# A change to a kernel

A Trainium2 kernel in raw Bass. Each change is traced through the code before it is run; then its result is given, and at the end why.

## The inputs

From the reference program:

~~~python
D_MODEL = 2048
BATCH = 1
SEQ = 256
DEPTH = 2
N_MIXERS = 2
N_RET_LAYERS = (DEPTH + 1) // 2
N_GDN_LAYERS = DEPTH // 2
N_MEM = 256
MIX_WIDTH = 2 * D_MODEL
TOK_WIDTH = 3 * MIX_WIDTH // 4
MEM_WIDTH = MIX_WIDTH - TOK_WIDTH
QK_HEAD_DIM = 128
N_QK_HEADS = TOK_WIDTH // 256
QK_WIDTH = N_QK_HEADS * QK_HEAD_DIM
RET_V_HEAD_DIM = TOK_WIDTH // N_QK_HEADS
GDN_V_HEAD_DIM = 128
N_GDN_V_HEADS = TOK_WIDTH // GDN_V_HEAD_DIM
GDN_GQA = N_GDN_V_HEADS // N_QK_HEADS
MEM_HEADS = 4
MEM_HEAD_DIM = MEM_WIDTH // MEM_HEADS
CONV_WIDTH = 4
CHUNK = 64
ROPE_BASE = 10000.0
CONV_CH = 2 * QK_WIDTH + TOK_WIDTH
RET_COLS = CONV_CH + MEM_WIDTH + MIX_WIDTH
GDN_COLS = RET_COLS + 2 * N_GDN_V_HEADS
DEEPNORM_ALPHA = (2.0 * DEPTH) ** 0.25
DEEPNORM_BETA = (8.0 * DEPTH) ** -0.25
LN_EPS = 1e-5
NORM_EPS = 1e-6
DEPTH_2 = 1
MIX_WIDTH_2 = D_MODEL
POOL_WIDTH = MIX_WIDTH_2 // 2
POOL_WINDOWS = (2, 4, 8, 16)
POOL_GROUP = POOL_WIDTH // len(POOL_WINDOWS)
HGRN_HEAD_DIM = 128
def setup_inputs(seed=0):
    out = dict(first_inputs(seed))
    for name, value in second_inputs(seed + 1).items():
        if name != "x":
            out[name + "_2"] = value
    return out
def setup_inputs(seed=0):
    import zlib
    import numpy as np
    out = dict(_drawn_inputs(seed))
    spreads = {}
    factors = {'ret_norm_g': 8.0,
     'gdn_norm_g': 21.652,
     'pool_b_2': 5.017,
     'mem': 3.738,
     'w_mem_kv': 3.703}
    for name, (base, spread) in spreads.items():
        noise = np.random.default_rng([zlib.crc32(name.encode()), seed]).standard_normal(out[name].shape)
        drawn = base * np.exp(spread * noise) if base else spread * noise
        out[name] = jnp.asarray(drawn.astype(out[name].dtype))
    for name, factor in factors.items():
        out[name] = (out[name] * factor).astype(out[name].dtype)
    return out
~~~

## The kernel

This version passes the check below. Parts that the changes do not touch are left out, as marked.

~~~python
import math
from contextlib import ExitStack
import numpy as np
import concourse.bass as bass
from concourse import mybir
P = 128
SEQ, D = 256, 2048
TT = SEQ // P
MIX = 2 * D
TOK = 3 * MIX // 4
MEMW = MIX - TOK
QKW = TOK // 2
CONV = 2 * QKW + TOK
NVH = TOK // P
COL = 512
KB = 4
# ... lines 17 to 19 left out
BR = GROUPS + MGROUPS
# ... lines 21 to 26 left out
LEVELS = [2 ** i for i in range(7)]
# ... lines 28 to 33 left out
C_ID, C_TRI, C_SAME, C_OWN, C_LV = 0, P, 2 * P, 3 * P, 4 * P
SQ = 8
# ... lines 36 to 53 left out
        size, at = LEVELS[n], C_PAIR + pair_columns(n)
# ... lines 55 to 60 left out
        at = C_DEC + h * 2 * P
# ... lines 62 to 65 left out
        at = C_POOL + n * 3 * P
# ... lines 67 to 72 left out
PHASES = [
# ... lines 74 to 76 left out
    ("ret", GROUPS, [["o0"], ["o1"], ["s0", "ba"], ["s1", "bb"]]),
    ("att0", MGROUPS, [["ba"], ["bb"], ["s0", "o0"], ["s1", "o1"]]),
    ("mem1", 1, turned_fills()),
    ("kv1", 1, [[], [], [], []]),
# ... lines 81 to 90 stand in the diff
    ("hgrn", 2, [
        ["fa", "ga", "d0"] + [f"l{s}" for s in LEVELS[0::2]] + ["o0"],
        ["fb", "gb", "d1"] + [f"l{s}" for s in LEVELS[1::2]] + ["o1"],
        ["ka", "qa", "x", "ba"], ["kb", "qb", "tb", "bb"]]),
    ("pool", 2, [["da"], ["db"], ["ya"], ["yb"]]),
    ("h3", 1, turned_fills()),
    ("mlp", FFG, [["ba"], ["bb"], [], []]),
]
def fill(phase, step, g=0):
    for bank in range(4):
        before = 0
        for name, rounds, steps in PHASES:
            if name == phase and step in steps[bank]:
                return bank, g * len(steps[bank]) + (before + steps[bank].index(step) + 1)
            before += rounds * len(steps[bank])
    raise KeyError((phase, step))
# ... lines 107 to 112 left out
U_GDN = U_KV1 + 4
# ... lines 114 to 121 left out
W_GDN = W_KV1 + 4
# ... lines 123 to 125 left out
B_L1, B_HG, B_MLP = BR, 2 * BR, 2 * BR + 4
def build(nc, x_in, mem_in, pos_in, w_ret, ret_g, w_gdn, conv_w, a_log, dt_bias, gdn_g, w_kv, w_out,
# ... lines 128 to 132 left out
    with ExitStack() as ctx:
# ... lines 134 to 157 left out
        cv, sq = sb("cv", 1024), sb("sq", 1024)
        kn, vn, st = sb("kn", COL), sb("vn", COL), sb("st", COL)
# ... lines 160 to 165 left out
        ident, tri, same = (cst[:, c:c + P] for c in (C_ID, C_TRI, C_SAME))
        own, place = cst[:, C_OWN:C_OWN + P // SQ], cst[:, C_OWN + P // SQ:C_OWN + P // SQ + SQ]
        near, inv = sb("near", 8 * SQ), sb("inv", 8 * SQ)
        s_inv, s_low, s_val, s_state, s_eps, s_root, s_out, s_tail = (
            scales[:, a:b] for a, b in ((0, 4), (4, 12), (12, 20), (20, 24), (24, 28), (28, 32), (32, 40), (40, 44)))
# ... lines 171 to 175 left out
        accs = [psum(f"acc{p}") for p in range(2)]
        banks = [psum(f"bank{p}") for p in range(2)]
# ... lines 178 to 184 left out
        filled = [sem(f"filled{b}") for b in range(4)]
        emptied = [sem(f"emptied{b}") for b in range(4)]
# ... lines 187 to 213 left out
            "tail_ready": "tile 0's new values with their decays",
# ... lines 215 to 269 left out
            def wide(m, w, col):
                for j in range(4):
                    load(m, j,
                         (lambda v: v[:, 0:2, :], w[COL * j:COL * j + 256, ds(col, COL)]),
                         (lambda v: v[:, 2:4, :], w[COL * j + 256:COL * j + COL, ds(col, COL)]))
# ... lines 275 to 321 left out
            def layer(m, w, wo):
                wide_qk(m, w, 0)
                wide(m + 1, w, 2 * QKW)
                wide(m + 2, w, CONV + MEMW)
                with sp.Fori(1, GROUPS) as g:
                    at = 4 * g + (m - 1)
                    wide_qk(at, w, g)
                    wide(at + 1, w, 2 * QKW + COL * g)
                    wide(at + 2, w, CONV + MEMW + COL * g)
                    tall(at + 3, wo, COL * (g - 1))
                m += 3 + 4 * (GROUPS - 1)
                for g in range(MGROUPS):
                    wide(m, w, CONV + COL * g)
                    wide(m + 1, w, CONV + MEMW + TOK + COL * g)
                    m += 2
                for b in range(MGROUPS + 1):
                    tall(m + b, wo, COL * (GROUPS - 1 + b))
# ... lines 339 to 375 left out
        def _(pe):
# ... lines 377 to 425 left out
            def wide(m, pair, taken, added, between=None):
                if not (isinstance(taken, int) and taken == 0):
                    pe.wait_ge(wide_taken, 2 * taken)
                if not (isinstance(added, int) and added <= 0):
                    pe.wait_ge(out_added, 2 * added)
                for j in range(4):
                    sub(m, j, a_hi, a_lo, 4 * j, pair, j == 0, j == 3, between)
            def in_place(phase, step, g=0):
                b, n = fill(phase, step, g)
                pe.wait_ge(emptied[b], n)
# ... lines 436 to 454 left out
            def take(phase, step, g=0):
                b, n = fill(phase, step, g)
                if not (isinstance(n, int) and n == 1):
                    pe.wait_ge(emptied[b], n - 1)
                return bank[b], filled[b]
# ... lines 460 to 489 left out
                def between(q):
                    if q in (0, 1, 3):
                        turn_chunk((1, 2, None, 3)[q])
                    if more:
                        more(q)
# ... lines 495 to 531 left out
            def gdn_gates_turned():
# ... lines 533 to 537 left out
                tr.then_inc(done, 1)
# ... lines 539 to 548 left out
            def gdn_keys(g):
                pe.wait_ge(s["silu_done"], 3 * g + 1)
# ... lines 551 to 553 left out
                for h in range(2):
                    at = COL + h * SEQ
                    tr = pe.transpose(dst[:, h * P:(h + 1) * P], cv[:, at:at + P], ident)
                tr.then_inc(done, 1)
            def pairs(step, g, off):
                dst, done = take("gdn", step, g)
                for t in range(TT):
                    for h in range(2):
                        at = h * SEQ + t * P
                        mm = pe.matmul(dst[:, (2 * t + h) * P:(2 * t + h + 1) * P], cv[:, COL + at:COL + at + P],
                                       cv[:, off + at:off + at + P], start=True, stop=True)
                mm.then_inc(done, 1)
            def gdn_queries(g):
                pe.wait_ge(s["squared"], 2 * g + 2)
                dst, done = take("gdn", "ss", g)
                for n, off in enumerate((COL, 0)):
                    for t in range(TT):
                        for h in range(2):
                            at = off + h * SEQ + t * P
                            c = 4 * n + 2 * t + h
                            mm = pe.matmul(dst[:, c:c + 1], sq[:, at:at + P], ones[:, 0:1], start=True, stop=True)
                mm.then_inc(done, 1)
# ... lines 576 to 579 left out
            def gdn_level_p(g, n):
# ... lines 581 to 587 left out
                for hh in range(4):
# ... lines 589 to 591 left out
                    mm = pe.matmul(dst[:, hh * P:(hh + 1) * P], merged(n)[:, hh * P:(hh + 1) * P], right, start=True, stop=True)
                mm.then_inc(done, 1)
            def gdn_level_n(g, n):
                size = LEVELS[n]
                in_place("gdn", f"p{size}", g)
                dst, done = take("gdn", f"n{size}", g)
                for hh in range(4):
# ... lines 599 to 601 left out
                    mm = pe.matmul(dst[:, hh * P:(hh + 1) * P], pi[:, hh * P:(hh + 1) * P], right, start=True, stop=True)
                mm.then_inc(done, 1)
# ... lines 604 to 623 stand in the diff
                    in_place("gdn", "kn", g)
                    dst, done = take("gdn", "st", g)
                    for h in range(2):
                        mm = pe.matmul(dst[:, h * SEQ:(h + 1) * SEQ], kn[:, h * P:(h + 1) * P], xi[:, h * SEQ:(h + 1) * SEQ],
                                       start=True, stop=True)
                    mm.then_inc(done, 1)
                    in_place("gdn", "vn0", g)
# ... lines 631 to 644 stand in the diff
                if n == 4:
                    in_place("gdn", "vn1", g)
                    per_head("o1", g, lambda hh: head(1, dt_, hh), vn)
            def att_scores(phase, g):
                pe.wait_ge(s["att_q_turned"], n_att(phase) + g + 1)
                for t in range(TT):
                    dst, done = take(phase, f"s{t}", g)
                    for h in range(2):
                        for k in range(2):
                            c = 2 * h + k
                            mm = pe.matmul(dst[:, h * SEQ:(h + 1) * SEQ], cv[:, c * SEQ + t * P:c * SEQ + (t + 1) * P],
                                           mk[:, (4 * g + c) * SEQ:(4 * g + c + 1) * SEQ], start=k == 0, stop=k == 1)
                    mm.then_inc(done, 1)
            def n_att(phase):
                return 0 if phase == "att0" else MGROUPS
            def att_out(phase, g):
                pe.wait_ge(s["att_p_turned"], n_att(phase) + g + 1)
                for t in range(TT):
                    dst, done = take(phase, f"o{t}", g)
                    for h in range(2):
                        for k in range(2):
                            at = h * COL + k * SEQ + t * P
                            v = k * 1024 + g * COL + h * SEQ
# ... lines 668 to 694 stand in the diff
                body(0, 0, True)
                body(1, 1)
# ... lines 697 to 722 left out
            def gdn_steps(g, q):
# ... lines 724 to 727 left out
                if q == 17:
                    pe.wait_ge(s["silu_done"], 3 * g + 2)
                    pairs("qk", g, 0)
# ... lines 731 to 733 left out
                    gdn_base(g)
                if q in (23, 25, 27, 29):
# ... lines 736 to 743 stand in the diff
                pe.wait_ge(wide_taken, 2 * (W_HG + 4 * g + 1 + n))
                turn_natural("hgrn", (("fa", "fb"), ("qa", "qb"))[n], g, (n0, n1)[n])
            def hgrn_diagonal(g):
                in_place("hgrn", "qa", g)
                in_place("hgrn", "qb", g)
                pe.wait_ge(s["ksc_ready"], g + 1)
                for t in range(TT):
                    dst, done = take("hgrn", f"d{t}", g)
                    for hh in range(4):
                        at = hh * SEQ + t * P
                        mm = pe.matmul(dst[:, hh * P:(hh + 1) * P], lw[:, at:at + P], cv[:, at:at + P], start=True, stop=True)
                    mm.then_inc(done, 1)
            def hgrn_level(g, n):
                pe.wait_ge(s["lev_ready"], 8 * g + n + 1)
                ks, qs = (xi, ui)[n % 2], dn[:, (n % 2) * COL:(n % 2 + 1) * COL]
                dst, done = take("hgrn", "x" if n == 7 else f"l{LEVELS[n]}", g)
                for hh in range(4):
                    c = slice(hh * P, (hh + 1) * P)
                    left = ks[:, hh * SEQ:hh * SEQ + P] if n == 7 else ks[:, c]
                    mm = pe.matmul(dst[:, c], left, qs[:, c], start=True, stop=True)
                mm.then_inc(done, 1)
            def hgrn_turn_back(g):
                in_place("hgrn", "l64", g)
                dst, done = take("hgrn", "tb", g)
                for hh in range(4):
                    at = (2 * hh + 1) * P
                    tr = pe.transpose(dst[:, hh * P:(hh + 1) * P], dt_[:, at:at + P], ident)
                tr.then_inc(done, 1)
            def hgrn_out(g):
# ... lines 773 to 775 left out
                for t in range(TT):
                    dst, done = take("hgrn", f"o{t}", g)
                    for hh in range(4):
# ... lines 779 to 782 left out
                        mm = pe.matmul(to, own, (vn, st)[t][:, at:at + P], start=t == 0, stop=True)
                    mm.then_inc(done, 1)
            def pool_bands(g):
# ... lines 786 to 788 left out
                for n, step in enumerate(("da", "db")):
                    dst, done = take("pool", step, g)
                    band = big[:, 2048 + (2 * g + n) * 384:2048 + (2 * g + n + 1) * 384]
                    for k in range(2):
# ... lines 793 to 795 left out
                        mm = pe.matmul(dst[:, k * SEQ + P:(k + 1) * SEQ], src[:, COL + c:COL + c + P], band[:, 2 * P:384],
                                       start=False, stop=True)
                    mm.then_inc(done, 1)
            def pool_maps(g):
                in_place("pool", "da", g)
                in_place("pool", "db", g)
                for n, step in enumerate(("ya", "yb")):
                    dst, done = take("pool", step, g)
                    for c in range(2):
                        for k in range(2):
                            at = 4096 + ((2 * g + n) * 2 + k) * SEQ + c * P
                            mm = pe.matmul(dst[:, c * SEQ:(c + 1) * SEQ], big[:, at:at + P],
                                           cv[:, (2 * n + k) * SEQ:(2 * n + k + 1) * SEQ], start=k == 0, stop=k == 1)
                    mm.then_inc(done, 1)
            def turn_columns(q):
                if q == 5:
                    pe.wait_ge(s["rows_loaded"], 16 * N_LOADS)
                    for r, rows in enumerate((N_ROWS, 96, 96)):
                        tr = pe.transpose(acc[1][0][:, r * P:r * P + rows], zs[0:rows, r * P:(r + 1) * P], ident[0:rows, 0:rows])
                    tr.then_inc(s["cols_turned"], 1)
# ... lines 816 to 829 left out
            kv_units("kv1", U_KV1, W_KV1, 4 * B_L1, lambda q: turn_mem("mem1", 1, 3) if q == 1 else None, "mem1", 2,
                     lambda c: turn_x("x1", x_sb, 1, c))
            def gate_steps(q):
                if q == 0:
                    in_place("x1", "f6")
                    in_place("x1", "f7")
                    gdn_gates()
                if q == 1:
# ... lines 838 to 847 stand in the diff
                    hgrn_level(g, (q - 8) // 2)
# ... lines 849 to 854 left out
            def beside(n):
                def between(q):
                    for g in range(2):
                        hgrn_steps(g, 8 * (n - 2 - 4 * g) + q)
# ... lines 859 to 894 left out
        def _(act):
# ... lines 896 to 932 left out
            def full(phase, step, g=0):
                b, n = fill(phase, step, g)
                act.wait_ge(filled[b], n)
# ... lines 936 to 1003 left out
            def root(n, dst, src, count, scale):
                act.wait_ge(s["stats"], n)
# ... lines 1006 to 1026 stand in the diff
                            z_out(phase, g, at + 2, pair)
                        steps(g, 24 + q, at, pair)
                    if first:
                        unit(at, first_steps, 2)
# ... lines 1031 to 1038 stand in the diff
                        unit(at + 2, in_z)
                        unit(at + 3, in_out)
# ... lines 1041 to 1051 left out
                def weights(g):
                    if g:
                        act.wait_ge(s["att_p_turned"], n_att(att) + g)
                    for t in range(TT):
                        bk, done = full(att, f"s{t}", g)
                        act.wait_ge(s["mneg"], 2 * (n_att(att) + g) + t + 1)
# ... lines 1058 to 1097 left out
            def is_first(g):
                return isinstance(g, int) and g == 0
            def z_out(phase, g, m, pair):
                if not is_first(g):
                    b, n = fill(phase, "ba", g - 1)
                    act.wait_ge(filled[b], n)
                wide_out(m, pair, ACT.Silu, tiles(zs))
            def ret_steps(g, n, at, pair):
                if n == 10:
                    if not is_first(g):
                        b, c = fill("ret", "s1", g - 1)
                        act.wait_ge(emptied[b], c)
                    decays(g)
                if n == 18:
                    if not is_first(g):
                        b, c = fill("ret", "o1", g - 1)
                        act.wait_ge(filled[b], c)
# ... lines 1115 to 1119 left out
            def first_tap(dst, tile, step, g):
                b, n = fill("gdn", step, g)
                act.wait_ge(filled[b], n)
# ... lines 1123 to 1127 left out
            def silu(buf, n, g):
                c = slice(n * COL, (n + 1) * COL)
                act.activation(buf[:, c], buf[:, c], ACT.Silu).then_inc(s["silu_done"], 1)
# ... lines 1131 to 1145 left out
            def gdn_steps(g, n, at, pair):
                if n == (8 if is_first(g) else 0):
                    if is_first(g):
                        act.wait_ge(s["sums_stored"], 16)
                    else:
# ... lines 1151 to 1157 stand in the diff
                    act.wait_ge(s["rows_here"], 16 * g + 16)
                    for t in range(TT):
                        for hh in range(4):
                            c = slice(t * COL + hh * P, t * COL + (hh + 1) * P)
                            at_g = TT * NVH + t * NVH + hh
                            bias = gates[:, at_g:at_g + 1] if is_first(g) else gates[:, ds(4 * g + at_g, 1)]
# ... lines 1164 to 1166 left out
                if n == 13:
                    act.wait_ge(s["taps_ready"], g + 1)
                    if not is_first(g):
                        b, c = fill("gdn", "qs", g - 1)
                        act.wait_ge(filled[b], c)
                    first_tap(cv, 2, "k", g).then_inc(s["conv_begun"], 1)
                    first_tap(cv, 0, "q", g).then_inc(s["conv_begun"], 1)
                if n == 15:
                    for i, step in ((1, "k"), (0, "q")):
                        b, c = fill("gdn", step, g)
                        act.wait_ge(emptied[b], c)
                        silu(cv, i, g)
                        act.wait_ge(s["silu_done"], 3 * g + 2 - i)
                        c = slice(i * COL, (i + 1) * COL)
                        act.activation(sq[:, c], cv[:, c], ACT.Square).then_inc(s["squared"], 1)
                if n == 17:
                    copy_out("gdn", "kn", g, kn[:, 0:2 * P], lambda b: b[:, 0:2 * P])
                if n == 18:
                    b, c = fill("gdn", "ss", g)
                    act.wait_ge(filled[b], c)
                    act.activation(s_root, bank[b][:, 0:4], ACT.Sqrt, bias=eps_sb[:, 1:2]).then_inc(s["key_root"], 1)
                if n == 18:
                    if not is_first(g):
                        b, c = fill("gdn", "o1", g - 1)
                        act.wait_ge(filled[b], c)
                    wide_out(at + 1, 1 - pair, ACT.Copy, tiles(n1), taken=W_GDN + 3 * g + 1)
                if n == 21:
                    first_tap(sq, 4, "va", g).then_inc(s["conv_begun"], 1)
                    first_tap(sq, 6, "vb", g).then_inc(s["conv_begun"], 1)
# ... lines 1196 to 1203 left out
                if n == 24:
                    for i, step in enumerate(("va", "vb")):
# ... lines 1206 to 1213 stand in the diff
                        to = t * COL + hh * P
                        op = act.activation(n1[:, to:to + P], b[:, hh * P:(hh + 1) * P], ACT.Copy,
                                            scale=s_val[:, 4 * t + hh:4 * t + hh + 1])
                    op.then_inc(done, 1)
                if n == 36:
                    b, done = full("gdn", "vn0", g)
# ... lines 1220 to 1230 left out
                if n == 41:
                    act.wait_ge(s["norms_arg"], g + 1)
                    act.activation(s_out, s_out, ACT.Sqrt).then_inc(s["out_root"], 1)
                if n == 42:
                    act.wait_ge(s["norms_ready"], g + 1)
# ... lines 1236 to 1335 left out
            act.activation(zs[0:n48, 0:SEQ], b[0:n48, 0:SEQ], ACT.Copy).then_inc(emptied[fill("gates", "abt")[0]], 1)
            def gate_steps(q):
# ... lines 1338 to 1348 left out
            def gate_sums(q):
# ... lines 1350 to 1355 left out
                act.activation(sq[0:n48, 0:P], b[0:n48, 0:P], ACT.Copy).then_inc(done, 1)
                act.wait_ge(done, fill("gates", "turned")[1])
# ... lines 1358 to 1364 stand in the diff
            layer_norm(1)
            turned_unit(U_HG, "h2", U_ATT1 + 7, C_MP)
            def hgrn_steps(g, q):
# ... lines 1368 to 1370 left out
                if q == -6:
                    if g == 0:
                        act.wait_ge(s["inverse_rms"], 1)
# ... lines 1374 to 1387 stand in the diff
                        act.activation(bank[to][:, :], dn[:, n * COL:(n + 1) * COL], ACT.Ln).then_inc(filled[to], 1)
                if q == 7 + g:
                    for n, step in enumerate(("qa", "qb")):
                        copy_out("hgrn", step, g, cv[:, n * COL:(n + 1) * COL])
                if q == 10:
                    wide_out(u + 2, 0, ACT.Copy, lambda t: (vn, st)[t][:, :], 0)
                if q == 18:
                    wide_out(u + 3, 1, ACT.Sigmoid, tiles(zs), 0)
                for n in range(8):
                    if q == (8 + 2 * n if n else 9):
# ... lines 1398 to 1400 left out
                        else:
                            for step in ("qa", "qb"):
                                b, c = fill("hgrn", step, g)
                                act.wait_ge(emptied[b], c)
                        act.activation(banks[1][:, :], (sq, br)[n % 2][:, :], ACT.Exp).then_inc(s["lev_exp"], 1)
# ... lines 1406 to 1409 left out
            def beside(n):
                def between(q):
                    for g in range(2):
                        hgrn_steps(g, 8 * (n - 2 - 4 * g) + q)
                return between
            def pool_parts(g):
                act.wait_ge(s["pool_mapped"], g + 1)
                act.activation(a_hi[:, g * KB * SEQ:(g + 1) * KB * SEQ], (sq, br)[g][:, :], ACT.Copy).then_inc(s["pool_hi"], 1)
# ... lines 1418 to 1420 left out
            def in_o0(q):
# ... lines 1422 to 1424 left out
                if q == 6:
                    b, c = fill("hgrn", "o1", 1)
                    act.wait_ge(filled[b], c)
# ... lines 1428 to 1435 left out
            def in_o1(q):
                if q == 2:
                    wide_out(U_P0 + 2, 1, ACT.Copy, tiles(n1), 0)
                if q == 5:
                    b, c = fill("pool", "yb", 0)
                    act.wait_ge(filled[b], c)
# ... lines 1442 to 1455 left out
            def relu_out(g, pair):
                if not (isinstance(g, int) and g == 0):
                    b, n = fill("mlp", "bb", g - 1)
                    act.wait_ge(filled[b], n)
# ... lines 1460 to 1486 left out
        def _(dve):
# ... lines 1488 to 1494 left out
            def turned(phase, step, g):
                b, n = fill(phase, step, g)
                dve.wait_ge(filled[b], n)
            def copied(phase, step, g=0):
                b, n = fill(phase, step, g)
                dve.wait_ge(emptied[b], n)
            def a_part(f, phase, count, scale=None):
                b, done = full(phase, f"f{f}")
                dve.wait_ge(a_hi_in, 8 * count + f + 1)
# ... lines 1504 to 1541 left out
            def squares(buf, order):
                return buf.rearrange(f"p ({order} c) -> p b t c", t=TT, b=KB)
# ... lines 1544 to 1553 left out
            def turn_out(phase, g, src, rows=range(4), steps=("ba", "bb")):
                (a, na), (b, nb) = (fill(phase, step, g) for step in steps)
                dst = banks[a // 2][:, :]
                for i in rows:
                    if i == 0:
                        for bk, n in ((a, na), (b, nb)):
                            if not (isinstance(n, int) and n == 1):
                                dve.wait_ge(emptied[bk], n - 1)
                    if i < 3:
                        turn_rows(dst, src, i)
                    else:
# ... lines 1565 to 1570 stand in the diff
                        dve.wait_ge(s["first_tile"], early)
                    else:
# ... lines 1573 to 1582 left out
            def ret_rotate(g, at, pair, first):
# ... lines 1584 to 1604 left out
                turn(lw, cv[:, :]).then_inc(s["qk_turned"], 1)
# ... lines 1606 to 1632 left out
            def ret_end(g, i):
# ... lines 1634 to 1646 left out
                turn_out("ret", g, br)
                b_parts("ret", g, i, ret_scale)
            def ret_scale(k):
# ... lines 1650 to 1656 stand in the diff
                        if tap == 2:
                            dve.wait_ge(s["conv_begun"], begun + i)
                        b, done = full("gdn", step, g)
                        for k in range(2):
                            at, tile = 64 + 8 * tap + first + k, (first + k) % 4
                            y = dst[:, tile * SEQ + shift:(tile + 1) * SEQ]
                            last = stt(out=y, in0=b[:, k * SEQ:(k + 1) * SEQ - shift], scalar=small[:, at:at + 1], in1=y,
                                       op0=MUL, op1=ADD)
                        if not tap:
# ... lines 1666 to 1673 stand in the diff
                    dve.tensor_copy(taps[:, :, 0:2], src[:, :, ds(2 * g, 2)])
                    dve.tensor_copy(taps[:, :, 2:4], src[:, :, ds(2 * g + 12, 2)])
                    last = dve.tensor_copy(taps[:, :, 4:8], src[:, :, ds(4 * g + 24, 4)])
                last.then_inc(s["taps_ready"], 1)
            def gdn_decay(g):
                dve.wait_ge(s["decay_ready"], g + 1)
                tt(by(dt_[:, :], 8), by(dn[:, :], 8), spread(tri, 8), MUL)
            rows = by(inv[:, :], 8)
            own_square = own.unsqueeze(1).unsqueeze(3).to_broadcast([P, 8, P // SQ, SQ])
            def gdn_lower(g):
                ss, ss_done = full("gdn", "ss", g)
                dve.wait_ge(s["key_root"], g + 1)
                dve.reciprocal(s_inv, s_root)
                ts(s_eps, ss[:, 4:8], EPS / QSCALE ** 2, EPS * EPS / QSCALE ** 2, MUL, ADD).then_inc(ss_done, 1)
# ... lines 1688 to 1702 left out
                kk, kk_done = full("gdn", "kk", g)
# ... lines 1704 to 1709 left out
                wide = by(pi[:, :], 8).rearrange("p m (b j) -> p m b j", j=SQ)
# ... lines 1711 to 1720 left out
            def gdn_base(g):
# ... lines 1722 to 1740 left out
                qk, qk_done = full("gdn", "qk", g)
# ... lines 1742 to 1746 left out
            def gdn_mid(g, adds):
                gdn_lower(g)
                dve.tensor_copy(rows, spread(place, 8))
                conv(sq, g, 4 * g + 3, (("va", 4), ("vb", 6)))
                gdn_base(g)
                for n in range(3, 7):
# ... lines 1753 to 1766 stand in the diff
                               in1=per(1, n1, hh), op0=MUL, op1=ADD)
                last.then_inc(done, 1)
            def gdn_sum(g):
                a, a_done = full("gdn", "qs", g)
                tt(by(xi[:, 0:COL], 4), by(a[:, :], 4), small[:, 28:32].unsqueeze(2).to_broadcast([P, 4, P]), MUL).then_inc(a_done, 1)
                dve.drain()
                b, _ = full("gdn", "o1", g)
                tt(b[:, :], b[:, :], xi[:, 0:COL], ADD)
# ... lines 1775 to 1785 stand in the diff
                dve.drain()
                dve.tensor_reduce(small[:, 218:226], by(tmp[:, :], 8), AX.X, ADD).then_inc(s["stats"], 1)
                between()
                dve.wait_ge(s["root_ready"], n + 1)
                dve.reciprocal(small[:, 234:242], small[:, 226:234])
# ... lines 1791 to 1823 left out
            def att_q(n, g, m, w):
                dve.wait_ge(sub_used, 8 * (m + 2 * g) + 8)
                dve.wait_ge(wide_taken, 2 * (w + 2 * g))
                turn(cv, accs[0][:, :]).then_inc(wide_taken, 2)
# ... lines 1828 to 1852 left out
            def ret_layer_body(g, at, pair, first=False):
                if not first:
# ... lines 1855 to 1877 stand in the diff
            def gdn_end(g, i, between):
                gdn_sum(g)
                gdn_out(g)
                between()
# ... lines 1882 to 1886 left out
            def layer(m, w, b0, body, end, att, n_att, beside=lambda j: None):
                body(0, m, 0, True)
                body(1, m + 3, 1)
                with dve.Fori(0, (GROUPS - 2) // 2) as r:
                    for g, pair in ((2 * r + 2, 0), (2 * r + 3, 1)):
                        body(g, 4 * g + (m - 1), pair)
                m += 3 + 4 * (GROUPS - 1)
                w += 3 * GROUPS
                b = b0 + GROUPS
                end(GROUPS - 1, b - 1, lambda: att_q(n_att, 0, m, w))
                att_largest(att, 0)
                att_weights(att, 0)
                att_gate(att, 0, w)
                turn_out(att, 0, br)
                att_q(n_att, 1, m, w)
                att_largest(att, 1)
                att_weights(att, 1)
                b_parts(att, 0, b, held=8)
                m += 4
                add(m, 0, 0, x_sb)
                add(m, 1, 0, x_sb)
                att_gate(att, 1, w)
                add(m, 2, 0, x_sb)
                turn_out(att, 1, br, (0, 1))
                add(m, 3, 0, x_sb)
                turn_out(att, 1, br, (2, 3))
                add(m + 1, 0, 0, x_sb)
                b_parts(att, 1, b + 1, held=12)
                for j in range(1, 4):
                    add(m + 1, j, 0, x_sb)
                m += 2
                def column_stats(j, tiles):
                    dve.drain()
                    for t in tiles:
                        at = 170 + 6 * (4 * t + j)
                        dve.bn_stats(small[:, at:at + 6], x_sb[:, t * D + j * COL:t * D + (j + 1) * COL])
                for j in range(3):
                    add(m, j, 0, x_sb)
                    column_stats(j, range(TT))
                    beside(j)
                for t in range(TT):
                    add(m, 3, 0, x_sb, (t,), 1 + n_att // 2)
                    column_stats(3, (t,))
                beside(3)
                dve.drain()
# ... lines 1932 to 2243 left out
~~~

## The check

Each version is built for the chip and then run in the instruction-level simulator with its race detector on. The run must end, and the outputs must be finite and agree with the reference within bounds. A version can fail by a data race, a semaphore race, a deadlock, NaN or inf, wrong values, a read of memory that it has not written, or a refusal by the build. The simulator fills memory that was never written with NaN and refuses most reads of bytes that still belong to an earlier tile. The race detector takes semaphore waits and drains, with what follows from them, as order. Queue order serves between TensorE's matmuls and transposes, except in the row-tile case below; on another engine it does not order a compute instruction's write after an earlier compute instruction's read, whatever the distance. It also counts as data races, when nothing orders them, two engines on one PSUM bank and 32-partition quadrant, reads included; two matmuls from different row tiles of one tiling mode into one bank and quadrant; and two Pool instructions in which different Q7 cores both read or both write the same 16 partitions, the cores being counted from each operand's start partition. A wait on an engine's compute instruction covers its earlier compute instructions. Most reads of SBUF or PSUM bytes last written under another tensor's name are refused, padding included.

## Change 1, to the kernel above

~~~diff
--- before.py
+++ after.py
@@ -81,10 +81,10 @@
     ("x1", 1, turned_fills()),
     ("gates", 1, [["abt", "ab"], ["cum"], ["last"], ["turned"]]),
     ("gdn", GROUPS, [
-        ["q", "kk", "rep"] + [f"p{s}" for s in LEVELS[3:]] + ["vn0", "qs"],
-        ["k", "kn", "ss", "va"] + [f"n{s}" for s in LEVELS[3:]] + ["o0", "o1"],
-        ["qk", "va2", "st", "vn1", "ba"],
-        ["vb", "vb2", "ks", "bb"],
+        ["q", "kk", "rep"] + [f"p{s}" for s in LEVELS[3:]] + ["vn0"],
+        ["k", "kn", "ss", "va"] + [f"n{s}" for s in LEVELS[3:]],
+        ["qk", "va2", "st", "ks", "vn1", "ba"],
+        ["vb", "vb2", "o0", "qs", "o1", "bb"],
     ]),
     ("att1", MGROUPS, [["ba"], ["bb"], ["s0", "o0"], ["s1", "o1"]]),
     ("h2", 1, turned_fills()),
@@ -604,20 +604,23 @@
             def gdn_v(g):
                 pe.wait_ge(wide_taken, 2 * (W_GDN + 3 * g + 2))
                 turn_natural("gdn", ("va", "vb"), g, n1)
-            def gdn_v_back(g, t):
-                pe.wait_ge(s["silu_done"], 3 * g + 3)
-                dst, done = take("gdn", ("va2", "vb2")[t], g)
-                for k in range(4):
-                    tr = pe.transpose(dst[:, k * P:(k + 1) * P], sq[:, k * SEQ + t * P:k * SEQ + (t + 1) * P], ident)
-                tr.then_inc(done, 1)
             def per_head(step, g, lhs, rhs):
                 dst, done = take("gdn", step, g)
                 for hh in range(4):
                     mm = pe.matmul(dst[:, hh * P:(hh + 1) * P], lhs(hh), rhs[:, hh * P:(hh + 1) * P], start=True, stop=True)
                 mm.then_inc(done, 1)
+            def from_state(step, off, g):
+                dst, done = take("gdn", step, g)
+                for h in range(2):
+                    at = off + h * SEQ + P
+                    mm = pe.matmul(dst[:, h * SEQ:(h + 1) * SEQ], cv[:, at:at + P], st[:, h * SEQ:(h + 1) * SEQ],
+                                   start=True, stop=True)
+                mm.then_inc(done, 1)
             def gdn_run(g, n):
                 if n == 0:
                     in_place("gdn", "n64", g)
+                    in_place("gdn", "va2", g)
+                    in_place("gdn", "vb2", g)
                     per_head("vn0", g, lambda hh: head(0, xi, hh), n1[:, 0:COL])
                 if n == 1:
                     pe.wait_ge(s["tail_ready"], g + 1)
@@ -631,14 +634,9 @@
                     per_head("o0", g, lambda hh: head(0, dt_, hh), vn)
                 if n == 2:
                     in_place("gdn", "st", g)
-                    for step, off in (("ks", COL), ("qs", 0)):
-                        dst, done = take("gdn", step, g)
-                        for h in range(2):
-                            at = off + h * SEQ + P
-                            mm = pe.matmul(dst[:, h * SEQ:(h + 1) * SEQ], cv[:, at:at + P], st[:, h * SEQ:(h + 1) * SEQ],
-                                           start=True, stop=True)
-                        mm.then_inc(done, 1)
+                    from_state("ks", COL, g)
                 if n == 3:
+                    from_state("qs", 0, g)
                     in_place("gdn", "ks", g)
                     pe.wait_ge(s["turned_back"], 4 * g + 4)
                     per_head("vn1", g, lambda hh: head(1, ui, hh), xi[:, COL:2 * COL])
@@ -668,27 +666,36 @@
                             mm = pe.matmul(dst[:, h * SEQ:(h + 1) * SEQ], ui[:, at:at + P], mv[:, v:v + SEQ],
                                            start=k == 0, stop=k == 1)
                     mm.then_inc(done, 1)
-            def layer(m, w, b0, steps, phase, att, first_steps, placing, count, last_steps=None):
+            def layer(m, w, b0, steps, phase, att, first_steps, placing, count, last_steps=None, spread_first=False):
+                def begun(g, q):
+                    if spread_first and isinstance(g, int) and g == 0:
+                        at = q - 24
+                        steps(0, 17 + at if at < 14 else 19 + at)
+                    else:
+                        steps(g, q)
                 def body(g, pair, first=False):
                     at = m if first else 4 * g + (m - 1)
                     wq = w + 3 * g
                     b = b0 + g - 1
                     def in_v(q):
                         if not first:
-                            steps(g - 1, 40 + q)
+                            begun(g - 1, 40 + q)
                         steps(g, 8 + q)
                     def in_z(q):
-                        steps(g - 1, 48 + q)
+                        begun(g - 1, 48 + q)
                         steps(g, 16 + q)
                     def in_first_z(q):
-                        steps(g, 16 + 2 * q)
-                        steps(g, 17 + 2 * q)
+                        if spread_first:
+                            begun(g, 24 + q)
+                        else:
+                            steps(g, 16 + 2 * q)
+                            steps(g, 17 + 2 * q)
                     if first:
                         wide_of_new(at, pair, wq - 1, 0, first_steps, placing, count)
                         wide(at + 1, 1 - pair, wq, 4 * b0, in_v)
                         wide(at + 2, pair, wq + 1, 4 * b0, in_first_z)
                     else:
-                        wide(at, pair, wq - 1, 4 * b - 1, lambda q: steps(g - 1, 32 + q))
+                        wide(at, pair, wq - 1, 4 * b - 1, lambda q: begun(g - 1, 32 + q))
                         wide(at + 1, 1 - pair, wq, 4 * b, in_v)
                         wide(at + 2, pair, wq + 1, 0, in_z)
                         tall(at + 3, b, 1 - pair, wq + 3, (phase, g - 1), lambda q: steps(g, 24 + q))
@@ -736,8 +743,6 @@
                     gdn_level_p(g, 3 + (q - 23) // 2)
                 if q in (24, 26, 28, 30):
                     gdn_level_n(g, 3 + (q - 24) // 2)
-                if q in (24, 26):
-                    gdn_v_back(g, (q - 24) // 2)
                 if q in range(33, 38):
                     gdn_run(g, q - 33)
             def hgrn_turn(g, n):
@@ -838,10 +843,12 @@
                     gdn_gates_turned()
                 if q == 5:
                     gdn_sums()
-            layer(U_GDN, W_GDN, B_L1, gdn_steps, "gdn", "att1", gate_steps, "x1", 3)
+            layer(U_GDN, W_GDN, B_L1, gdn_steps, "gdn", "att1", gate_steps, "x1", 3, spread_first=True)
             def hgrn_steps(g, q):
-                if q in (-1, 3):
-                    hgrn_turn(g, (q + 1) // 4)
+                if q == -1:
+                    hgrn_turn(g, 0)
+                if q == 3 + g:
+                    hgrn_turn(g, 1)
                 if q == 6:
                     hgrn_diagonal(g)
                 if q in range(8, 23, 2):
@@ -1006,21 +1013,38 @@
                 act.activation(small[:, dst:dst + count], src, ACT.Sqrt, scale=scale, bias=eps_sb[:, 1:2]).then_inc(s["root_ready"], 1)
             def head_roots(n):
                 root(n, 226, small[:, 218:226], 8, 1.0 / P)
-            def layer(m, w, b0, steps, phase, att, first_steps=None, after=None, last_steps=lambda q: None):
+            def layer(m, w, b0, steps, phase, att, first_steps=None, after=None, last_steps=lambda q: None,
+                      spread_first=False):
+                def first_places(at):
+                    if at < 4:
+                        return (16 + at,)
+                    if at < 16:
+                        return (17 + at,)
+                    if at < 22:
+                        return (19 + at,)
+                    return {22: (41, 42), 23: ()}.get(at, (24 + at,))
                 def body(g, pair, first=False):
                     at = m if first else 4 * g + (m - 1)
                     before = m if isinstance(g, int) and g == 1 else at - 4
+                    def begun(q):
+                        if spread_first and isinstance(g, int) and g == 1:
+                            for n in first_places(q - 24):
+                                steps(0, n, before, 1 - pair)
+                        else:
+                            steps(g - 1, q, before, 1 - pair)
                     def in_qk(q):
                         if isinstance(g, int) and g == 1 and q == 2:
                             z_out(phase, 0, m + 2, 0)
-                        steps(g - 1, 32 + q, before, 1 - pair)
+                        begun(32 + q)
                         steps(g, q, at, pair)
                     def in_v(q):
-                        if not first:
-                            steps(g - 1, 40 + q, before, 1 - pair)
+                        if not first and q != 5:
+                            begun(40 + q)
                         steps(g, 8 + q, at, pair)
+                        if not first and q == 5:
+                            begun(40 + q)
                     def in_z(q):
-                        steps(g - 1, 48 + q, before, 1 - pair)
+                        begun(48 + q)
                         steps(g, 16 + q, at, pair)
                     def in_out(q):
                         if q == 2:
@@ -1031,8 +1055,12 @@
                         unit(at + 1, in_v)
                         for q in range(8):
                             half(at + 2, q)
-                            steps(g, 16 + 2 * q, at, pair)
-                            steps(g, 17 + 2 * q, at, pair)
+                            if spread_first:
+                                for n in first_places(q):
+                                    steps(0, n, at, pair)
+                            else:
+                                steps(g, 16 + 2 * q, at, pair)
+                                steps(g, 17 + 2 * q, at, pair)
                     else:
                         unit(at, in_qk)
                         unit(at + 1, in_v)
@@ -1151,7 +1179,7 @@
                         act.wait_ge(s["decay_ready"], g)
                     src = log_decays[:, ds(4 * g, 4), :].partition_broadcast(P)
                     act.dma_start(cb[:, 0:1024].rearrange("p (t h c) -> p t h c", t=TT, h=4), src).then_inc(s["rows_here"], 16)
-                if n == (11 if is_first(g) else 4):
+                if n == (11 if is_first(g) else 8 if isinstance(g, int) and g == 1 else 4):
                     if not is_first(g):
                         b, c = fill("gdn", "n64", g - 1)
                         act.wait_ge(filled[b], c)
@@ -1206,8 +1234,8 @@
                         b, c = fill("gdn", step, g)
                         act.wait_ge(emptied[b], c)
                     act.activation(sq[:, :], sq[:, :], ACT.Silu).then_inc(s["silu_done"], 1)
-                if n in (27, 29):
-                    t = (n - 27) // 2
+                if n in (31, 32):
+                    t = n - 31
                     act.wait_ge(s["values_scaled"], g + 1)
                     b, done = full("gdn", ("va2", "vb2")[t], g)
                     for hh in range(4):
@@ -1358,7 +1386,7 @@
                 act.dma_start(log_decays.rearrange("t h c -> (t h) c"), sq[0:n48, 0:P]).then_inc(s["sums_stored"], 16)
                 act.wait_ge(s["gate_dve"], 2)
                 act.activation(gates[:, 4 * n48:5 * n48], n1[:, 288:336], ACT.Exp).then_inc(s["gate_step"], 1)
-            layer(U_GDN, W_GDN, B_L1, gdn_steps, "gdn", "att1", gate_steps)
+            layer(U_GDN, W_GDN, B_L1, gdn_steps, "gdn", "att1", gate_steps, spread_first=True)
             act.wait_ge(s["branch_ready"], 2 * BR)
             ln_rows(1)
             ahead(U_HG)
@@ -1374,14 +1402,14 @@
                     wide_out(u, 0, ACT.Copy, tiles(n0), 0)
                 if q == 2:
                     wide_out(u + 1, 1, ACT.Copy, tiles(n1), 0)
-                if q == 3 + 2 * g:
+                if q == 3 + g:
                     for n, step in enumerate(("fa", "fb")):
                         b, _ = full("hgrn", step, g)
                         to, c = fill("hgrn", ("ka", "kb")[n], g)
                         act.wait_ge(emptied[to], c - 1)
                         act.activation(bank[to][:, :], b[:, :], ACT.Sigmoid, scale=-1.0).then_inc(filled[to], 1)
                         act.activation(b[:, :], b[:, :], ACT.Sigmoid).then_inc(s["forget_ready"], 1)
-                if q == 5 + 2 * g:
+                if q == 5 + g:
                     for n, step in enumerate(("ga", "gb")):
                         to, c = fill("hgrn", step, g)
                         act.wait_ge(emptied[to], c - 1)
@@ -1565,6 +1593,20 @@
                         turn_rows(dst, src, i, range(3))
                         turn_rows(dst, src, i, (3,), slice(0, 2)).then_inc(filled[a], 1)
                         turn_rows(dst, src, i, (3,), slice(2, 4)).then_inc(filled[b], 1)
+            def turn_v(g, i):
+                (a, na), (b, nb) = fill("gdn", "va2", g), fill("gdn", "vb2", g)
+                if i == 0:
+                    dve.wait_ge(s["silu_done"], 3 * g + 3)
+                    dve.wait_ge(emptied[a], na - 1)
+                    dve.wait_ge(emptied[b], nb - 1)
+                def square(j, tiles):
+                    return dve.transpose(squares(banks[a // 2], "t b")[32 * j:32 * (j + 1), :, tiles, 32 * i:32 * (i + 1)],
+                                         squares(sq, "b t")[32 * i:32 * (i + 1), :, tiles, 32 * j:32 * (j + 1)])
+                for j in range(4 if i < 3 else 3):
+                    square(j, slice(0, TT))
+                if i == 3:
+                    square(3, slice(0, 1)).then_inc(filled[a], 1)
+                    square(3, slice(1, 2)).then_inc(filled[b], 1)
             def add(m, j, pair, dst, tiles=range(TT), early=0):
                 for t in tiles:
                     if early and t == 0:
@@ -1650,7 +1692,7 @@
                 return small[:, 104 + k:105 + k]
             def per(t, buf, hh):
                 return buf[:, t * COL + hh * P:t * COL + (hh + 1) * P]
-            def conv(dst, g, begun, tiles):
+            def conv(dst, g, begun, tiles, between=lambda tap: None):
                 for tap in (2, 1, 0):
                     shift = 3 - tap
                     for i, (step, first) in enumerate(tiles):
@@ -1666,8 +1708,10 @@
                             last.then_inc(done, 1)
                     if tap:
                         dve.drain()
+                        between(tap)
             def gdn_group(g):
                 dve.tensor_copy(by(small[:, 0:48], 12), by(gates[:, :], 12)[:, :, ds(4 * g, 4)])
+            def gdn_taps(g):
                 for half in range(2):
                     taps = by(small[:, 64 + 16 * half:80 + 16 * half], 2)
                     src = by(cols[:, P * (1 + half):P * (1 + half) + 96], 2)
@@ -1753,14 +1797,20 @@
                     gdn_level_p(g, n)
                     if n >= 4:
                         adds(n - 4)
+                    if n < 5:
+                        turn_v(g, 2 * n - 6)
                     gdn_level_n(g, n)
+                    if n < 5:
+                        turn_v(g, 2 * n - 5)
                 adds(3)
                 copied("gdn", "vn0", g)
                 b, _ = full("gdn", "vn0", g)
                 tt(by(xi[:, 0:COL], 4), by(b[:, :], 4), s_tail.unsqueeze(2).to_broadcast([P, 4, P]), MUL).then_inc(s["tail_ready"], 1)
+            def gdn_gate(g):
                 b, _ = full("gdn", "o0", g)
                 dve.wait_ge(wide_taken, 2 * (W_GDN + 3 * g + 3))
                 tt(br[:, 0:COL], b[:, :], zs[:, 0:COL], MUL).then_inc(s["gated"], 1)
+            def gdn_state(g):
                 b, done = full("gdn", "ks", g)
                 for hh in range(4):
                     last = stt(out=per(1, xi, hh), in0=b[:, hh * P:(hh + 1) * P], scalar=s_state[:, hh:hh + 1],
@@ -1775,11 +1825,16 @@
                 dve.drain()
                 tt(br[:, COL:], b[:, :], zs[:, COL:], MUL).then_inc(s["gated"], 1)
             def gdn_out(g):
+                gdn_norms(g, 2)
+                gdn_norms(g, 1)
+            def gdn_norms(g, part):
+                if part == 1:
+                    dve.wait_ge(s["out_root"], g + 1)
+                    dve.reciprocal(s_out, s_out).then_inc(s["norms_ready"], 1)
+                    return
                 dve.wait_ge(s["out_squares"], 2 * g + 2)
                 stt(out=s_out.rearrange("p (n v) -> p n v", v=2), in0=small[:, 218:226].rearrange("p (n v) -> p n v", v=2), scalar=1.0 / P,
                     in1=s_eps.unsqueeze(2).to_broadcast([P, 4, 2]), op0=MUL, op1=ADD).then_inc(s["norms_arg"], 1)
-                dve.wait_ge(s["out_root"], g + 1)
-                dve.reciprocal(s_out, s_out).then_inc(s["norms_ready"], 1)
             def head_norm(src, tmp, n, between):
                 dve.drain()
                 tt(tmp[:, :], src[:, 0:1024], src[:, 0:1024], MUL)
@@ -1855,23 +1910,43 @@
                     ret_end(g - 1, g - 1)
                 ret_mid(g, at, pair, first, (lambda j: None) if first else (lambda j: add(at + 3, j, 1 - pair, x_sb)))
             def gdn_layer_body(g, at, pair, first=False):
-                if not first:
+                def queries_and_keys(rows):
+                    turn_out("gdn", g, accs[pair], rows, steps=("q", "k"))
+                second = isinstance(g, int) and g == 1
+                if second:
+                    gdn_taps(g)
+                elif not first:
                     gdn_sum(g - 1)
-                gdn_group(g)
-                if not first:
+                if not second:
+                    gdn_group(g)
+                    gdn_taps(g)
+                if not first and not second:
                     gdn_decay(g)
                     gdn_out(g - 1)
                 dve.wait_ge(sub_used, 8 * at + 8)
                 dve.wait_ge(wide_taken, 2 * (W_GDN + 3 * g))
-                turn_out("gdn", g, accs[pair], steps=("q", "k"))
+                queries_and_keys((0, 1))
+                if second:
+                    gdn_gate(g - 1)
+                queries_and_keys((2, 3))
                 dve.drain().then_inc(wide_taken, 2)
                 if first:
                     gdn_decay(g)
-                conv(cv, g, 4 * g + 1, (("k", 2), ("q", 0)))
+                if second:
+                    gdn_state(g - 1)
+                    gdn_sum(g - 1)
+                    gdn_group(g)
+                    conv(cv, g, 4 * g + 1, (("k", 2), ("q", 0)), lambda tap: gdn_norms(g - 1, tap))
+                    gdn_decay(g)
+                else:
+                    conv(cv, g, 4 * g + 1, (("k", 2), ("q", 0)))
                 if not first:
                     gdn_turn(g - 1)
                     b_parts("gdn", g - 1, B_L1 + g - 1, gdn_scale)
                 gdn_mid(g, (lambda j: None) if first else (lambda j: add(at + 3, j, 1 - pair, x_sb)))
+                if not first:
+                    gdn_gate(g)
+                    gdn_state(g)
             def gdn_turn(g):
                 dve.wait_ge(s["branch_ready"], B_L1 + g + 1)
                 turn_out("gdn", g, br)
~~~

### Trace

1. Hunks in diff order.
- PHASES "gdn": banks 0..3 now hold 8, 8, 6 and 6 fills per group. `ks` goes to bank 2; `o0`, `qs` and `o1` go to bank 3.
- PE: `gdn_v_back` is gone; `from_state` is added; `gdn_run(0)` waits for `va2` and `vb2`; `qs` moves to n == 3.
- PE `layer`: group 0's steps are remapped by `begun`. In `gdn_steps` the v_back calls go, and the call gets `spread_first`.
- PE `hgrn_steps`: second turn at q = 3+g.
- ACT `layer`: `first_places`, and q == 5 of `in_v` swaps order. Group 1's decay exps move to n = 8, and the value scaling to n = 31, 32. hgrn sigmoid and Ln steps move to 3+g and 5+g.
- DVE: `turn_v` writes banks 2 and 3 from `sq`. `conv` gets `between`. `gdn_group`, `gdn_mid` and `gdn_out` are split. The body has a special order for g = 1.

2. Bank counts. Per group, bank 2 is qk, va2, st, ks, vn1, ba, and bank 3 is vb, vb2, o0, qs, o1, bb. `fill` computes `g*len + before + index + 1`, so all engines see the same numbers. For group 0 relative to the phase start, va2 is fill 2 of bank 2 and vb2 is fill 2 of bank 3. Each is filled once in `turn_v`, by `square(3, slice(0, 1)).then_inc(filled[a], 1)` and its twin for b. ACT empties each at n = 31 and 32. Counts match.

3. Is the `turn_v` transpose right? The old PE code gave dst[p, k*128+c] = sq[c, k*256+t*128+p]. The new block takes source partitions 32i and columns 32j to destination partitions 32j and columns 32i, with source order "b t" and destination order "t b". Tile 0 lands in the first 512 columns (bank 2) and tile 1 in bank 3. The calls are 2n-6 and 2n-5 for n = 3, 4, so i = 0, 1, 2, 3. At i = 3, j runs 0..2 over both tiles, then j = 3 per tile. All 16 squares are written, in fp32. The values are the same.

4. Ordering of `turn_v`. At i == 0 it waits for `silu_done` 3g+3, then `emptied[a] >= na-1` (qk taken) and `emptied[b] >= nb-1` (vb taken). Both come from DVE work placed earlier in `gdn_mid`. PE's next use of bank 2 is `st`, whose take waits for va2 emptied; in bank 3 it is `o0`, which waits for vb2 emptied. ACT reads bank 2 only after `filled[a]`, while the last DVE write goes to bank 3. No bank conflict.

5. Who overwrites `sq` after DVE read it? Among the printed lines, ACT's Square at n = 15 of the next group follows `emptied` of k, which DVE raises later than `turn_v`. That wait covers the earlier reads.

6. `n1` before `vn0`: ACT writes it at 31 and 32. PE has `in_place("gdn", "va2", g)` and the same for vb2 ahead of the matmul. Closed by those waits.

7. PE trips for group 0. `in_first_z`: at 0..7 gives steps 17..24. Body 1 wide(at): at 8..13 gives 25..30, 14 gives 33, 15 gives 34. `in_v`: at 16, 17, 18 gives 35, 36, 37. Steps 31 and 32 are dropped, and neither appears in the printed tests. Step 16 is also dropped; the lines ahead of `if q == 17` are left out, so its content cannot be read.

8. ACT trips for group 0: at 0..3 gives 16..19, 4..15 gives 21..32, 16..21 gives 35..40, 22 gives 41 and 42. Printed tests 17, 18, 21, 24, 31, 32, 36, 41, 42 each occur once. Nothing printed tests 20, 33 or 34.

9. Deadlock around `vn0`? PE reaches step 33 at q = 6 of wide(at) and needs vb2 emptied, which ACT does at `in_qk` q = 7. ACT prepares weights ahead of PE, and half 7 belongs to sub 3 while PE has passed sub 2. DVE does not hold this up, because `turn_v(0, 3)` needs only n16 (step 26). ACT's `vn0` copy (36) is at `in_v` q = 1; DVE's `copied("gdn", "vn0")` follows. No cycle shows.

10. DVE in body 1: `gdn_taps(1)`, the q/k turn rows 0 and 1 (waits for vn0 and n64 emptied and sub_used), `gdn_gate(0)`, rows 2 and 3, `gdn_state(0)`, `gdn_sum(0)`, `gdn_group(1)`, `conv`. `gate` needs o0 (PE 34) and z, which ACT takes in `in_qk` q = 2. `state` needs ks (PE 35, `in_v` q = 0). `sum` needs qs (PE 36), which needs o0 emptied. Neither `gdn_gate` nor `gdn_sum` empties o0 or o1, so that release and the `out_squares` increments sit in left-out ACT lines between 36 and 41. If o0 were released after vn1's copy there, PE would stick at qs; the printed lines do not show that order. For group 0 that span maps to q = 42..45.

11. Does `gdn_group(1)` clobber `small[28:32]` early? It follows `gdn_sum(0)`, whose read is followed by `dve.drain()`. `gdn_taps(1)` writes small[64:96]. Group 0's DVE reads end in convs with drains after taps 2 and 1, and later waits such as emptied vb cover tap 0; ACT's first taps were awaited through `conv_begun`.

12. The q == 5 swap. ACT step (1, 13) waits for `taps_ready` 2 and filled qs, then overwrites `cv`. PE reads `cv` for ks and qs only before that fill, so it is ordered. DVE has issued the q/k fills before `gdn_sum(0)`. `conv` tap 2 needs those ACT writes, and `gdn_norms(0, 2)` then needs `out_squares` 2, available after ACT's next step 40. Part 1 waits for `out_root` (41), then releases 42. ACT step (1, 15) comes at q = 7, after 42. This chain is acyclic; without the swap ACT would do 40 first, which also waits on DVE's `gdn_sum`.

13. Group 1's exps at n = 8: they wait for n64 of group 0 (PE step 30, wide(at) q = 5). `dn` was read by `gdn_decay(0)` long before. `gdn_decay(1)` follows `gdn_sum(0)`, hence filled o1, so PE's reads of `dt_` are done.

14. Later groups: `gdn_gate` and `gdn_state` at the body's end keep the old sequence. q/k turns no longer wait for o1 emptied. `cv` is guarded by filled qs, `n1` by filled o1 at ACT step 18, `bb` by emptied o1 through `turn_out`.

15. hgrn: for g = 1, ACT's ka/kb at q = 4 and PE's qa turn at q = 4. The turn's take waits for ka emptied by a count, and Ln at 6 waits through `emptied[to]`. Only positions move; fills per bank keep their order.

16. Weighing: no fault is certain from printed lines. The riskiest new access is `turn_v` writing banks 2 and 3, closed by the two `emptied` waits and the `silu_done` wait. The remaining risk is a cycle around `qs` behind `o0` in bank 3. The forecast is a pass.

Verdict before the run: it passes the check (chance of passing: 77 in 100).

### Result

The version failed with a data race.

~~~text
RaceCondition: Single-core race (core 0)
WRITE(bank0) without proper synchronization with prior op READ(bank0) which is DVE instruction #851, but this WRITE is only synchronized with DVE instructions through #845.
Prior Instruction I-16068 : DVE TensorTensor wait:S[filled0]>=26 out=[dt.float32@big_set+3072:[[6144, 128], [1, 512]]] in=[dt.float32@bank0_set:[[1024, 128], [1, 512]], dt.float32@scales_set+40:[[48, 128], [1, 4], [0, 128]]] op=AluOpType.mult  update:S[tail_ready]++1
Current Instruction I-16079 : DVE StreamTranspose wait:S[emptied1]>=25 out=[dt.float32@bank0_set:[[1024, 32], [128, 8], [1, 32]]] in=[dt.float32@acc1_set:[[1024, 32], [128, 4], [512, 2], [1, 32]]] 
~~~

## Trying a fix

DVE instruction #851 is the `gdn_mid` product that reads `vn0` in bank 0 and raises `tail_ready`; the `>=26` on `filled0` is its own wait. The later write is the q/k `turn_out` of group 1, whose `emptied1` wait for 25 orders DVE only through #845.

Before the change bank 0 ended in `qs`, which DVE itself released in `gdn_sum`. PHASES now ends it in `vn0`, whose release likely comes from ACT's step 36, so it says nothing of DVE's read. For g = 1 the change also moved `gdn_gate`, `gdn_state` and `gdn_sum` behind the first rows. From g = 2 on, `gdn_gate` first waits for `o0`, which PE issues after its `tail_ready` wait.

Group 1 therefore needs a wait for `tail_ready` to reach g before the rows. This keeps the new order.

~~~diff
--- before.py
+++ after.py
@@ -1916,4 +1916,5 @@
                 if second:
                     gdn_taps(g)
+                    dve.wait_ge(s["tail_ready"], g)
                 elif not first:
                     gdn_sum(g - 1)
~~~

`tail_ready` rises once per group on the very instruction that reads bank 0, so a wait for 1 in body 1 orders that read before every q/k row. The awaited instruction stands earlier in DVE's own queue, so the wait adds no cycle and changes no count. What remains is a fault this race hid: the order of `o0`'s release, `qs` and ACT's swapped step 13 rests partly on left-out lines. A pass is likely. Chance of passing: 82 in 100.

The patched version passed the check.

The pass confirms that the wait on `tail_ready` orders the read, and that the cycle around `qs` does not occur; the patched version was not run on a chip. The patch cures the fault for the check and gives up no part of the change; the first rows now wait for that product to complete. "Group 1 therefore needs a wait" is too narrow, since a `dve.drain()` also counts as order. That ACT's step 36 releases `vn0` was a guess at left-out lines.

## Why change 1 failed

The rule is the check's own: on an engine other than TensorE, queue order does not order a compute instruction's write after an earlier compute instruction's read, whatever the distance. `copied("gdn", "vn0", g)` shows that the release of `vn0` is met before DVE's multiply, so no wait on that count can cover the multiply. Before the change, the lines that are now `gdn_gate` and `gdn_state` stood in `gdn_mid` after it, with waits for `o0` and `ks`, and `gdn_sum(g - 1)` with its `dve.drain()` ran before the turn.

A chip is probably unharmed. The Trainium skill's PSUM page calls the VectorE queue strict FIFO, and the same-engine hazards measured on its VectorE page are reads after writes, removed by one intervening DVE op; here six tap copies intervene. That this carries over to a write after a read is an inference, not run.

On a chip. Only the checker objects to this; by the code and the pages no harm to the result on a chip follows (not run).

The trace in hindsight. Step 10 listed the DVE order of body 1 and looked for cycles and blocked releases. It never set the first `queries_and_keys((0, 1))` against the last DVE read of bank 0. Step 9 even noted that `copied("gdn", "vn0")` follows ACT's copy, which is why `emptied` says nothing about the later `tail_ready` multiply.

Step 14 observed that the q/k turns no longer wait for `o1` emptied, then checked `cv`, `n1` and `bb`, but not the PSUM banks that the turns write. It also looked at later groups, where `gdn_gate`, `gdn_state` and `gdn_sum` still come before the turn.

The printed code pointed to the gap: `vn0` ends bank 0's list, `gdn_sum` moved below the turn for `second`, and `gdn_taps` holds no wait or drain. The waits for `sub_used` and `wide_taken` also stand before the rows; where PE raises `sub_used` is left out, and it is the message that shows that neither wait covers the multiply. Step 2's fill counts were right, but they count releases, not every reader. Step 16 was wrong to call `turn_v` the riskiest new access and a cycle around `qs` the remaining risk: the race lay in the q/k rows, and no cycle occurred.

To carry over. When work containing a wait or a `drain()` is moved below a write on the same engine, TensorE aside, list that engine's last reads of the bytes written, in PSUM or SBUF, and check that each is still covered by a wait or drain ahead of the write. An `emptied` count met before a second read of the same fill does not cover that read.
